# A change to a kernel

A Trainium2 kernel in raw Bass for eight cores. Each change is traced through the code before it is run; then its result is given, and at the end why.

## The inputs

From the reference program:

~~~python
D_MODEL = 1024
BATCH = 1
SEQ = 1024
DEPTH = 1
N_MEM = 256
MLSTM_HEADS = 4
MLSTM_HEAD_DIM = D_MODEL // 8
SB_HEADS = 4
SB_HEAD_DIM = D_MODEL // 16
MEM_HEADS = 4
MEM_HEAD_DIM = D_MODEL // 16
D_MLSTM = MLSTM_HEADS * MLSTM_HEAD_DIM
D_SB = SB_HEADS * SB_HEAD_DIM
D_MEMX = MEM_HEADS * MEM_HEAD_DIM
D_MIX = D_MLSTM + D_SB + D_MEMX
CONV_WIDTH = 4
CHUNK = 128
Q_BLOCK = 128
EPS = 1e-6
SPLIT_SIZES = (D_MLSTM,) * 5 + (MLSTM_HEADS, MLSTM_HEADS) + (D_SB,) * 4 + (D_MEMX,) * 2
D_IN = sum(SPLIT_SIZES)
kernel_name = "hybrid_mlstm_stickbreak_memxattn_layer"
_drawn_inputs = setup_inputs
def setup_inputs(seed: int = 0) -> dict:
    key = jax.random.key(seed)
    ks = jax.random.split(key, 16)
    f32 = jnp.float32
    nrm = lambda k, s: jax.random.normal(k, s, f32)
    return {
        "x": nrm(ks[0], (BATCH, SEQ, D_MODEL)),
        "mem": nrm(ks[1], (BATCH, N_MEM, D_MODEL)),
        "g_pre": 1.0 + 0.05 * nrm(ks[2], (D_MODEL,)),
        "w_in": nrm(ks[3], (D_MODEL, D_IN)) * D_MODEL ** -0.5,
        "conv_w": nrm(ks[4], (CONV_WIDTH, 2 * D_MLSTM)) * CONV_WIDTH ** -0.5,
        "conv_b": 0.01 * nrm(ks[5], (2 * D_MLSTM,)),
        "i_bias": 0.1 * nrm(ks[6], (MLSTM_HEADS,)),
        "f_bias": jnp.linspace(3.0, 6.0, MLSTM_HEADS, dtype=f32) + 0.1 * nrm(ks[7], (MLSTM_HEADS,)),
        "g_mlstm_head": 1.0 + 0.05 * nrm(ks[8], (D_MLSTM,)),
        "g_sb_head": 1.0 + 0.05 * nrm(ks[9], (D_SB,)),
        "g_mem_head": 1.0 + 0.05 * nrm(ks[10], (D_MEMX,)),
        "g_mem": 1.0 + 0.05 * nrm(ks[11], (D_MODEL,)),
        "w_mem_kv": nrm(ks[12], (D_MODEL, 2 * D_MEMX)) * D_MODEL ** -0.5,
        "w_out": nrm(ks[13], (D_MIX, D_MODEL)) * D_MIX ** -0.5,
        "g_post": 1.0 + 0.05 * nrm(ks[14], (D_MODEL,)),
    }
def setup_inputs(seed=0):
    import zlib
    import numpy as np
    out = dict(_drawn_inputs(seed))
    spreads = {}
    factors = {'conv_b': 21.575,
     'i_bias': 200.0,
     'g_mlstm_head': 15.199,
     'g_sb_head': 4.649,
     'g_mem_head': 4.639,
     'g_mem': 3.259}
    for name, (base, spread) in spreads.items():
        noise = np.random.default_rng([zlib.crc32(name.encode()), seed]).standard_normal(out[name].shape)
        drawn = base * np.exp(spread * noise) if base else spread * noise
        out[name] = __import__('jax').numpy.asarray(drawn.astype(out[name].dtype))
    for name, factor in factors.items():
        out[name] = (out[name] * factor).astype(out[name].dtype)
    return out
~~~

## The kernel

This version passes the check below. Parts that the changes do not touch are left out, as marked.

~~~python
from contextlib import ExitStack
import concourse.bass as bass
from concourse import mybir
ALU = mybir.AluOpType
ACT = mybir.ActivationFunctionType
AX_X = mybir.AxisListType.X
F32 = mybir.dt.float32
F32R = mybir.dt.float32r
BF16 = mybir.dt.bfloat16
NCORES = 8
P = 128
S = 1024
D = 1024
KT = D // P
NT = S // P
OWN = NT - 1
PRIOR = S - P
HALF = 512
NM = 256
H = 4
DH = 128
DA = 64
CW = 4
VW = DH + 1
HALO = 4
NQ = P + HALO
EPS = 1e-6
NEG = -1e30
C_QM, C_KM, C_VM, C_OM, C_ZM, C_IF = 0, 512, 1024, 1536, 2048, 2560
C_QS, C_KS, C_VS, C_ZS, C_QC, C_ZC = 2568, 2824, 3080, 3336, 3592, 3848
PT_CW, PT_CB, PT_GPRE, PT_GMEM, PT_GHEAD, N_PT = 0, 32, 40, 48, 56, 64
PW = 256
# ... lines 33 to 40 stand in the diff
             "z_m0": C_ZM, "z_m1": C_ZM + PW}
IN_PANELS = list(PANEL_COL)
# ... lines 43 to 53 stand in the diff
BANK |= {"q_sc": 0, "k_m00": 2, "k_m01": 3, "k_m10": 0, "k_m11": 1, "q_m0": 2, "q_m1": 3}
V_ORDER = [OWN] + list(range(OWN))
BANK |= {f"v_m0_{t}": n % 4 for n, t in enumerate(V_ORDER)}
BANK |= {"q_m2": 0, "q_m3": 1, "k_m20": 2, "k_m21": 3, "z_sc": 0, "k_m30": 2, "k_m31": 3}
BANK |= {f"v_m1_{t}": (1, 0, 2, 3)[n] for n, t in enumerate(V_ORDER[:4])}
BANK |= {"oz0": 1}
BANK |= {f"v_m1_{t}": (0, 2, 3)[n % 3] for n, t in enumerate(V_ORDER[4:])}
BANK |= {"oz1": 1, "out_b": 3, "out_a": 2}
GROUPS = list(BANK)
G = {name: n for n, name in enumerate(GROUPS)}
WARM_UP = 10
LOW = 2 * KT
WEIGHTS_STAY = [(0, i, k) for k in range(KT) for i in range(2)] + [(1, 0, k) for k in range(KT)]
WEIGHTS_MOVE = [(i, 0, k) for k in range(KT) for i in range(2)] + [(0, 1, k) for k in range(KT)]
PASSES = ((0, 0), (1, 0), (0, 1))
CONV = [("k", 0), ("k", 1), ("q", 0), ("q", 1), ("q", 2), ("q", 3), ("k", 2), ("k", 3)]
ROUNDS = [(0, 1), (2, 3), (4, 5), (6,)]
def hybrid_block(nc, x, x_t, gate_in, mem, mem_t, params, w_in, w_vs, w_mem, w_out, g_post, out):
    with ExitStack() as ctx:
# ... lines 73 to 109 left out
        panel_at("T", r_t, "wt")
        panel_at("K", r_kst, "wk")
        def home_of(name):
            return "VS" if name == "v_s" else HOME[name]
# ... lines 114 to 125 left out
        mt = place(again(r_kst), "mt", [P, 2, KT, NM], F32R)
        m_raw = place(again(r_kst, KT * NM * 4), "m_raw", [P, KT, NM])
        k_stack = place(again(r_kst), "k_stack", [P, H, S], F32R)
        xr_03 = place(again(r_t), "xr_03", [P, 4, D])
# ... lines 130 to 132 left out
        xr_45 = place(again(r_k), "xr_45", [P, 2, D])
# ... lines 134 to 139 left out
        xr_67 = place(again(r_v[0]), "xr_67", [P, 2, D])
        mraw = place(again(r_v[1]), "mraw", [P, 2, D])
        v_s = place(again(r_v[1]), "v_s", [P, NT, H * DA])
# ... lines 143 to 145 left out
        x_own, gpost = place(q, "x_own", [P, D]), place(q, "gpost", [P, D])
        rs_bc = place(again(r_bc), "rs_bc", [P, S])
        result = place(again(r_bc), "result", [P, D])
# ... lines 149 to 154 left out
        k_c = place(r_c, "k_c", [P, 2, NM])
# ... lines 156 to 167 left out
        rm_bc = place(q, "rm_bc", [P, NM])
# ... lines 169 to 175 left out
        gates = place(r_c, "gates", [P, D])
        r_gate["end"] = r_c["at"]
        q = again(r_gate)
        q_c = place(q, "q_c", [P, 2, P])
# ... lines 180 to 212 left out
        sso = place(r_c, "sso", [P, 2])
        rso = place(r_c, "rso", [P, 1])
        ps = ctx.enter_context(nc.psum_tensor("ps", [P, 8 * HALF], F32))
        def bank(b, n=HALF, off=0, parts=P):
            return ps[0:parts, b * HALF + off:b * HALF + off + n]
# ... lines 218 to 222 left out
        s_raw = {home: sem(f"s_raw_{home}") for home in ("S0", "S1", "S2", "T", "K", "H0", "H1", "H2")}
# ... lines 224 to 226 left out
        sq_act, sq_dve, means_ready, factors_ready, bc_done, bc_ready = (sem(n) for n in (
            "sq_act", "sq_dve", "means_ready", "factors_ready", "bc_done", "bc_ready"))
        norms_ready = sem("norms_ready")
        kc_copied, ks_copied, kc_scaled, ks_scaled, ks_high, ks_lowed = (sem(n) for n in (
            "kc_copied", "ks_copied", "kc_scaled", "ks_scaled", "ks_high", "ks_lowed"))
# ... lines 232 to 234 left out
        pj_done = sem("pj_done")
# ... lines 236 to 254 left out
        out_squared, res_ready = sem("out_squared"), sem("res_ready")
# ... lines 256 to 263 left out
        def release_of(name):
            return bank_free[BANK[name]], sum(BANK[n] == BANK[name] for n in GROUPS[:G[name] + 1])
# ... lines 266 to 280 left out
        def _(sp):
# ... lines 282 to 284 left out
            def panel(name, after=()):
                assert name == PANELS[len(fetched)], name
                before = [n for n in fetched if HOME[n] == HOME[name]]
                fetched.append(name)
                if before and before[-1] in LAST_USE:
                    sp.wait_ge(pj_done, G[LAST_USE[before[-1]]] + 1)
                src = (w_mem[("mem_k", "mem_v").index(name)] if name in ("mem_k", "mem_v") else w_vs if name == "v_s"
                       else w_out[int(name[3])] if name[:3] == "out" else w_in[IN_PANELS.index(name)])
                sp.dma_start(w_raw(name), src).then_inc(s_raw[HOME[name]], 16)
            for n in range(KT // 2):
                ks = slice(2 * n, 2 * n + 2)
                sp.dma_start(w_raw("k_s")[:, ks, :], w_in[IN_PANELS.index("k_s")][:, ks, :]).then_inc(s_ks[n], 16)
                sp.dma_start(x_raw[:, ks, 0:HALF], x_t[0][:, ks, :]).then_inc(s_xt[n], 16)
                if n == 0:
                    sp.dma_start(pt[:, :], params).then_inc(s_par, 16)
            fetched.append("k_s")
            for n in range(KT // 2):
                ks = slice(2 * n, 2 * n + 2)
                sp.dma_start(x_raw[:, ks, HALF:S], x_t[1][:, ks, :]).then_inc(s_xt[KT // 2 + n], 16)
            panel("mem_k")
# ... lines 305 to 312 stand in the diff
            panel("k_m0")
            panel("q_s")
            sp.wait_ge(sq_act, 2)
            sp.wait_ge(sq_dve, 2)
            panel("q_c")
            for h in range(H):
                sp.wait_ge(ks_lowed, h + 1)
                sp.dma_start(head_part(k_stack, h + 1)[:, h, :].bitcast(F32),
                             head_part(ks_low, h)[:, h // 2, :].bitcast(F32)).then_inc(ks_moved[h], 16)
            panel("v_m0")
            panel("q_m0")
            panel("k_m1")
            panel("q_m1")
# ... lines 326 to 334 stand in the diff
            sp.wait_ge(kv_done, len(ROUNDS))
            sp.wait_ge(n_done, 1)
            sp.dma_start(x_own[:, :], x[PRIOR:S, :]).then_inc(s_end, 16)
            sp.dma_start(gpost[:, :], bass.AP(g_post.tensor, 0, [[0, P], [1, D]])).then_inc(s_end, 16)
            panel("out2")
            panel("out3")
            sp.wait_ge(pj_done, G["v_m1_1"] + 1)
            panel("out0")
            sp.wait_ge(pj_done, G["v_m1_3"] + 1)
            panel("out1")
            for half in range(2):
                sp.wait_ge(res_ready, half + 1)
                cs = slice(HALF * half, HALF * half + HALF)
                sp.dma_start(out[:, cs], result[:, cs]).then_inc(s_result, 16)
            sp.wait_ge(s_result, 32)
        @block.gpsimd
        def _(pool):
# ... lines 352 to 372 left out
            lowered = []
            def low(name):
                assert name == LOW_POOL[len(lowered)], name
                lowered.append(name)
                pool.wait_ge(w_hi, HI_ORDER.index(name) + 1)
                raw, hi, lo = w_raw(name), w_part(name, 0), w_part(name, 1)
                for k in range(0, KT, PIECE):
                    ks = slice(k, k + PIECE)
                    ins = pool.tensor_tensor(lo[:, ks, :], raw[:, ks, :], hi[:, ks, :].bitcast(F32), ALU.subtract)
                ins.then_inc(w_lo, 1)
            low("v_s")
            low("k_m0")
            pool.wait_ge(bc_ready, 1)
            pool.wait_ge(ks_copied, 4)
            for m in range(2):
                for n in range(2):
# ... lines 389 to 410 stand in the diff
            low("out2")
            low("out0")
            low("out1")
        @block.tensor
        def _(pe):
            htp, mtp = (ht[:, 0], ht[:, 1]), (mt[:, 0], mt[:, 1])
            def wait_high(name):
                pe.wait_ge(w_hi, HI_ORDER.index(name) + 1)
            def wait_low(name):
                if name in LOW_DVE:
                    pe.wait_ge(w_lo_dve, LOW_DVE.index(name) + 1)
                else:
                    pe.wait_ge(w_lo, LOW_POOL.index(name) + 1)
            def open_group(name):
                before = [n for n in GROUPS[:G[name]] if BANK[n] == BANK[name]]
                if before:
                    pe.wait_ge(*release_of(before[-1]))
                return BANK[name]
            def product(dst, stat, move, passes, panel, first=0, end=3 * KT):
                for n in range(first, end):
# ... lines 431 to 437 left out
            def features(name, panel, a, tok, first=0, end=3 * KT, src=htp):
                if first == 0:
                    open_group(name)
                last = product(bank(BANK[name], tok.stop - tok.start),
                               lambda i, k: w_part(panel, i)[:, k, P * a:P * a + P],
                               lambda j, k: src[j][:, k, tok], WEIGHTS_STAY, panel, first, end)
                if end == 3 * KT:
                    last.then_inc(pj_done, 1)
                return last
            def tokens(name, panels, t, src=htp):
                open_group(name)
                for a, panel in enumerate(panels):
                    n = VSW if panel == "v_s" else PW
                    last = product(bank(BANK[name], n, PW * a), lambda i, k: src[i][:, k, P * t:P * t + P],
                                   lambda j, k: w_part(panel, j)[:, k, 0:n], WEIGHTS_MOVE, panel)
                last.then_inc(pj_done, 1)
            def token_part(name, panel, t, part):
                if part == 0:
                    open_group(name)
                last = product(bank(BANK[name], PW), lambda i, k: htp[i][:, k, P * t:P * t + P],
                               lambda j, k: w_part(panel, j)[:, k, :], WEIGHTS_MOVE, panel, KT * part, KT * part + KT)
                if part == 2:
                    last.then_inc(pj_done, 1)
# ... lines 461 to 464 left out
            for half in range(2):
                tok = slice(HALF * half, HALF * half + HALF)
# ... lines 467 to 471 left out
                        for a in range(2):
                            features(f"k_s{half}{a}", "k_s", a, tok, 2 * k, 2 * k + 2)
                    if n:
                        if half == 0:
                            pe.wait_ge(ks_lo, n)
                        for a in range(2):
                            features(f"k_s{half}{a}", "k_s", a, tok, LOW + 2 * n - 2, LOW + 2 * n)
                if half == 0:
                    pe.wait_ge(ks_lo, KT // 2)
                for a in range(2):
                    features(f"k_s{half}{a}", "k_s", a, tok, LOW + KT - 2)
            pe.wait_ge(m_lo, KT)
            for n in range(2):
                features(f"mem_k{n}", "mem_k", n, slice(0, NM), src=mtp)
            for t in range(2):
# ... lines 487 to 493 stand in the diff
                                         ident[:, :], start=True, stop=True)
                    last.then_inc(bc_done, 1)
            tokens("q_sc", ("q_s", "q_c"), OWN)
            def gate_sums():
                pe.wait_ge(lf_ready, 1)
                pe.wait_ge(consts_ready, 1)
                pe.matmul(bank(7, OWN * H, H), tri[:, 0, :], lf[:, 0:OWN, :], start=True, stop=False,
                          skip_group_check=True)
                pe.matmul(bank(7, OWN * H), ones[:, :], lf_behind[:, :, :], start=False, stop=False,
                          skip_group_check=True)
                pe.matmul(bank(7, H, NT * H), tri[:, 1, :], lf[:, OWN, :], start=False, stop=True,
                          skip_group_check=True).then_inc(sums_done, 1)
            def key_part(a, half, part):
                features(f"k_m{a}{half}", f"k_m{a // 2}", a % 2, slice(HALF * half, HALF * half + HALF), KT * part,
                         KT * part + KT)
# ... lines 509 to 528 left out
            def sb_scores(h):
# ... lines 530 to 537 left out
                for n in range(2):
                    keys = slice(HALF * n, HALF * n + HALF)
# ... lines 540 to 542 left out
                pe.matmul(bank(5, P, HALF - P), identb[:, :], maskb[:, :], start=False, stop=True).then_inc(z_done, 1)
# ... lines 544 to 553 left out
            def sb_values(h):
# ... lines 555 to 557 left out
                for t in range(NT):
                    last = pe.matmul(bank(7, DA, DA * h), share_of(h)[:, P * t:P * t + P],
                                     v_s[:, t, DA * h:DA * h + DA], start=(t == 0), stop=(t == NT - 1))
                last.then_inc(av_done, 1)
            def own_queries(m):
# ... lines 563 to 572 left out
                last.then_inc(pj_done, 1)
            def mem_scores():
# ... lines 575 to 577 left out
                for h in range(H):
                    last = pe.matmul(bank(4 + h % 2, NM, NM * (h // 2)), head_part(q_c, h)[:, h // 2, :],
                                     head_part(k_c, h)[:, h // 2, :], start=True, stop=True)
# ... lines 581 to 599 left out
            def own_scores(p):
# ... lines 601 to 607 left out
                for n, h in enumerate((2 * p, 2 * p + 1)):
# ... lines 609 to 622 left out
            def turn_keys(p, r):
# ... lines 624 to 631 left out
                for j, t in enumerate(ROUNDS[r]):
# ... lines 633 to 636 left out
            def add_state(p, r):
# ... lines 638 to 642 left out
                for j, t in enumerate(ROUNDS[r]):
# ... lines 644 to 655 left out
            def turn_sc():
                pe.wait_ge(y_sc, 1)
                for m in range(H):
                    last = pe.transpose(bank(6, P, P * m), gates[:, HALF + P * m:HALF + P * m + P], ident[:, :])
# ... lines 660 to 734 left out
            tokens("z_sc", ("z_s", "z_c"), OWN)
# ... lines 736 to 743 left out
            tokens("oz0", ("o_m0", "z_m0"), OWN)
# ... lines 745 to 760 left out
            tokens_of = lambda a, panel, first, end: product(
                bank(BANK["oz1"], PW, PW * a), lambda i, k: htp[i][:, k, PRIOR:S],
                lambda j, k: w_part(panel, j)[:, k, :], WEIGHTS_MOVE, panel, first, end)
            tokens_of(0, "o_m1", 0, LOW)
            inter(1)
            tokens_of(0, "o_m1", LOW, 3 * KT)
            tokens_of(1, "z_m1", 0, 3 * KT).then_inc(pj_done, 1)
            def y_part(k, i):
                return yt_sc[i][:, k - H, :] if k >= H else yt_m[k // 2][i][:, k % 2, :]
            def output_b(ks, first, last_of_all):
                for k in ks:
                    for n, (i, j) in enumerate(PASSES):
                        for a, panel in enumerate(("out2", "out3")):
                            ins = pe.matmul(bank(BANK["out_b"], PW, PW * a), y_part(k, i), w_part(panel, j)[:, k, :],
                                            start=(first and k == ks[0] and n == 0 and a == 0),
                                            stop=(last_of_all and k == ks[-1] and n == 2 and a == 1),
                                            skip_group_check=True)
                return ins
            def output_a(ks, first, last_of_all):
                for k in ks:
                    for n, (i, j) in enumerate(PASSES):
                        ins = pe.matmul(bank(BANK["out_a"]), y_part(k, i), htp[j][:, k, 0:HALF],
                                        start=(first and k == ks[0] and n == 0),
                                        stop=(last_of_all and k == ks[-1] and n == 2))
                return ins
            early = [4, 5, 6, 7, 0, 1]
            pe.wait_ge(yt_high, 2)
            pe.wait_ge(yt_low, 2)
            open_group("out_a")
            wait_low("out1")
# ... lines 791 to 798 stand in the diff
            output_a([2, 3], False, True).then_inc(pj_done, 1)
        @block.scalar
        def _(act):
            chain = Chain(act, self_act)
            def func(dst, src, f, **kwargs):
                return act.activation(dst, src, f, **kwargs)
            act.preload_act_table_set("natural_log_exp_and_others")
            raised = []
            def high(name):
                assert name == HI_ORDER[len(raised)], name
                raised.append(name)
                act.wait_ge(s_raw[HOME[name]], 16 * sum(HOME[n] == HOME[name] and n != "k_s"
                                                        for n in PANELS[:PANELS.index(name) + 1]))
                func(w_part(name, 0), w_raw(name), ACT.Copy).then_inc(w_hi, 1)
            def x_high(half, n):
                tok = slice(HALF * half, HALF * half + HALF)
                act.wait_ge(s_xt[KT // 2 * half + n], 16)
                for k in (2 * n, 2 * n + 1):
                    func(ht[:, 0, k, tok], x_raw[:, k, tok], ACT.Copy, scale=pt[:, PT_GPRE + k:PT_GPRE + k + 1]
                         ).then_inc(hi_done, 1)
            def copy_group(name, dst, n, copied, count):
                act.wait_ge(pj_done, G[name] + 1)
                func(dst, bank(BANK[name], n), ACT.Copy).then_inc(copied, 1)
                act.wait_ge(copied, count)
                act.sem_inc(bank_free[BANK[name]], 1)
            def squares(src, t):
                chain(func(ps[:, 4 * HALF:6 * HALF], src, ACT.Square, accum_out=ssx[:, t:t + 1]))
# ... lines 826 to 828 left out
                act.wait_ge(s_ks[n], 16)
                ks = slice(2 * n, 2 * n + 2)
                func(w_part("k_s", 0)[:, ks, :], w_raw("k_s")[:, ks, :], ACT.Copy).then_inc(ks_hi, 1)
                x_high(0, n)
            for n in range(KT // 2):
                x_high(1, n)
            high("mem_k")
            act.wait_ge(s_mt, 16)
            for k in range(KT):
                func(mt[:, 0, k, :], m_raw[:, k, :], ACT.Copy, scale=pt[:, PT_GMEM + k:PT_GMEM + k + 1]
                     ).then_inc(m_hi, 1)
            for a in range(2):
                copy_group(f"k_s0{a}", k_s[:, a, 0:HALF], HALF, ks_copied, a + 1)
            high("mem_v")
            for a in range(2):
                copy_group(f"k_s1{a}", k_s[:, a, HALF:S], HALF, ks_copied, a + 3)
# ... lines 845 to 855 stand in the diff
            squares(mraw[:, 0, :], NT)
            for n in range(2):
                copy_group(f"mem_v{n}", v_c[:, n, :], NM, kc_copied, n + 3)
            act.wait_ge(means_ready, 1)
            chain(func(rsx[:, :], rsx[:, :], ACT.Ln))
            func(rsx[:, :], rsx[:, :], ACT.Exp, scale=-0.5).then_inc(factors_ready, 1)
            high("k_m0")
            high("q_s")
            act.wait_ge(bc_done, 1)
            func(rs_bc[:, :], ps[:, 4 * HALF:6 * HALF], ACT.Copy).then_inc(bc_ready, 1)
            func(rm_bc[:, :], bank(6, NM), ACT.Copy).then_inc(bc_ready, 1)
            high("q_c")
            for h in range(H):
                act.wait_ge(ks_scaled, h // 2 + 1)
                func(head_part(k_stack, h)[:, h, :], head_part(k_s, h)[:, h // 2, :], ACT.Copy).then_inc(ks_high, 1)
            act.wait_ge(fabs_ready, 1)
            chain(func(fabs[:, :, :], fabs[:, :, :], ACT.Exp, scale=-1.0))
            func(fabs[:, :, :], fabs[:, :, :], ACT.Ln, bias=onec[:, :]).then_inc(fsoft, 1)
            own_rs = rsx[:, OWN:OWN + 1]
            act.wait_ge(pj_done, G["q_sc"] + 1)
            b = BANK["q_sc"]
            for i in range(2):
                func(q_twice[:, :, i, :], bank(b, PW).rearrange("p (h e) -> p h e", h=H), ACT.Copy, scale=own_rs)
            func(sq[:, 0:PW], bank(b, PW, PW), ACT.Copy, scale=own_rs).then_inc(qt_ready, 1)
# ... lines 880 to 883 left out
            func(q_c[:, :, :].rearrange("p m t -> p (m t)"), bank(4, PW), ACT.Copy).then_inc(q_ready, 1)
            high("v_m0")
            act.wait_ge(mx_ready, 1)
            for h in range(H):
                at_max = 2 * (h % 2) + h // 2
                c = func(pc[:, NM * h:NM * h + NM], bank(4 + h % 2, NM, NM * (h // 2)), ACT.Exp,
                         bias=nmx[:, at_max:at_max + 1], scale=DA ** -0.5, accum_out=sums[:, h:h + 1])
# ... lines 891 to 894 left out
            for h in range(H):
                c = func(dm[:, h, :], dm[:, h, :], ACT.Exp, bias=cols[:, NT + 1, h:h + 1])
            c.then_inc(d_ready, 1)
            act.preload_act_table_set("sigmoid_and_others")
            def conv_first(kind, a):
                src, first, dst, c = conv_tile(kind, a)
                act.wait_ge(cv_scaled, conv_no(kind, a))
                func(dst, src[:, first:], ACT.Identity, bias=pt[:, PT_CB + c:PT_CB + c + 1],
                     scale=pt[:, PT_CW + 3 * KT + c:PT_CW + 3 * KT + c + 1]).then_inc(cv_first, 1)
            def conv_sigmoid(kind, a):
                src, first, dst, c = conv_tile(kind, a)
                act.wait_ge(cv_sum, conv_no(kind, a))
                func(src[:, first:], dst, ACT.Sigmoid).then_inc(cv_sig, 1)
            z = ps[:, 4 * HALF:6 * HALF]
            def sb_keep(h):
# ... lines 910 to 912 left out
                func(keep_of(h)[:, :], z, ACT.Sigmoid, scale=-(DA ** -0.5)).then_inc(k_ready, 1)
            def sb_beta(h):
                if h:
                    act.wait_ge(t_done, 2 * h)
                func(beta[:, :], z, ACT.Sigmoid, scale=DA ** -0.5).then_inc(b_ready, 1)
            def copy_values(p, n, t):
                name = f"v_m{p}_{t}"
                act.wait_ge(pj_done, G[name] + 1)
                func(v_m[p][:, t, :, 0:DH], bank(BANK[name], PW).rearrange("p (h e) -> p h e", h=2), ACT.Copy,
                     scale=rsx[:, t:t + 1]).then_inc(v_ready[p], 1)
                act.wait_ge(v_ready[p], n + 1)
                act.sem_inc(bank_free[BANK[name]], 1)
            def turned_shares(part):
                act.wait_ge(p_turned, part + 1)
                func(pc_t[:, HALF * part:HALF * part + HALF], bank(6), ACT.Copy).then_inc(pct_ready, 1)
            def norm_factors(n, cs):
                act.preload_act_table_set("natural_log_exp_and_others")
                act.wait_ge(means_ready, n + 1)
                chain(func(means[:, cs], means[:, cs], ACT.Ln))
                func(means[:, cs], means[:, cs], ACT.Exp, scale=-0.5).then_inc(norms_ready, 1)
            def turned_high(n, dst, width, first):
                act.wait_ge(yt_done, n)
                for m in range(width // P):
                    c = func(dst[0][:, m, :], bank(6, P, P * m), ACT.Copy,
                             scale=pt[:, PT_GHEAD + first + m:PT_GHEAD + first + m + 1])
# ... lines 938 to 941 left out
            sb_keep(1)
            turned_shares(1)
            high("q_m0")
            sb_beta(1)
            sb_keep(2)
            conv_first("k", 0)
            sb_beta(2)
            sb_keep(3)
            sb_beta(3)
            conv_sigmoid("k", 0)
            conv_first("k", 1)
            act.wait_ge(mem_sums_done, 1)
            for n, t in enumerate(V_ORDER[:2]):
                copy_values(0, n, t)
            conv_sigmoid("k", 1)
# ... lines 957 to 970 stand in the diff
            high("v_m1")
            conv_first("q", 2)
# ... lines 973 to 979 stand in the diff
            conv_sigmoid("k", 2)
            norm_factors(1, slice(0, 2 * H + 2))
            act.preload_act_table_set("sigmoid_and_others")
            high("z_m0")
            high("o_m1")
            conv_first("k", 3)
            copy_values(1, 0, V_ORDER[0])
            turned_high(1, yt_sc, HALF, H)
            copy_values(1, 1, V_ORDER[1])
            conv_sigmoid("k", 3)
            for n, t in enumerate(V_ORDER[2:4]):
                copy_values(1, n + 2, t)
            high("z_m1")
            def gate_sigmoid(p):
                act.wait_ge(pj_done, G[f"oz{p}"] + 1)
                if p:
                    act.wait_ge(z_gated, 1)
                func(og[:, :], bank(BANK[f"oz{p}"]), ACT.Sigmoid, scale=own_rs).then_inc(oz_sig, 1)
            gate_sigmoid(0)
            copy_values(1, 4, V_ORDER[4])
            high("out2")
            copy_values(1, 5, V_ORDER[5])
            high("out3")
            turned_high(2, yt_m[0], PW, 0)
            copy_values(1, 6, V_ORDER[6])
            high("out0")
            copy_values(1, 7, V_ORDER[7])
            high("out1")
# ... lines 1008 to 1018 stand in the diff
            chain = Chain(dve, self_dve)
            def squares(src, t):
                chain(dve.scalar_tensor_tensor(out=ps[:, 6 * HALF:8 * HALF], in0=src, scalar=1.0, in1=src, op0=ALU.mult,
                                               op1=ALU.mult, accum_out=ssx[:, t:t + 1]))
                dve.sem_inc(sq_dve, 1)
            def x_low(half, n):
                tok = slice(HALF * half, HALF * half + HALF)
                for k in (2 * n, 2 * n + 1):
                    dve.wait_ge(hi_done, KT * half + k + 1)
                    dve.scalar_tensor_tensor(out=ht[:, 1, k, tok], in0=x_raw[:, k, tok],
                                             scalar=pt[:, PT_GPRE + k:PT_GPRE + k + 1],
                                             in1=ht[:, 0, k, tok].bitcast(F32), op0=ALU.mult, op1=ALU.subtract
                                             ).then_inc(lo_done, 1)
            lowered = []
            def low(name):
                assert name == LOW_DVE[len(lowered)], name
                lowered.append(name)
                dve.wait_ge(w_hi, HI_ORDER.index(name) + 1)
                dve.tensor_tensor(w_part(name, 1), w_raw(name), w_part(name, 0).bitcast(F32), ALU.subtract
                                  ).then_inc(w_lo_dve, 1)
# ... lines 1039 to 1047 left out
            low("mem_k")
# ... lines 1049 to 1053 left out
            low("mem_v")
# ... lines 1055 to 1060 left out
            dve.wait_ge(s_x[1], 16)
            squares(xr_45[:, 1, :], 5)
            dve.wait_ge(s_x[2], 16)
            squares(xr_67[:, 1, :], 7)
            dve.wait_ge(s_mem, 16)
            squares(mraw[:, 1, :], NT + 1)
            dve.wait_ge(sq_act, 5)
            dve.tensor_scalar(rsx[:, :], ssx[:, :], 1.0 / D, EPS, ALU.mult, ALU.add).then_inc(means_ready, 1)
            dve.wait_ge(factors_ready, 1)
            def low_part_of_keys(h):
                dve.wait_ge(ks_high, h + 1)
                dve.tensor_tensor(head_part(ks_low, h)[:, h // 2, :], head_part(k_s, h)[:, h // 2, :],
                                  head_part(k_stack, h)[:, h, :].bitcast(F32), ALU.subtract).then_inc(ks_lowed, 1)
            for t in range(NT):
                dve.wait_ge(pj_done, G[f"v_s{t}"] + 1)
                b = BANK[f"v_s{t}"]
# ... lines 1077 to 1082 stand in the diff
            def per_head(t):
                return t.unsqueeze(2).broadcast_to([P, NT, H])
            dve.wait_ge(s_gate, 16)
            chain(dve.tensor_tensor(gt[:, :, :], gt[:, :, :], gbias.unsqueeze(1).broadcast_to([P, NT, 2 * H]), ALU.add))
            i_pre, f_pre = gt[:, :, 0:H], gt[:, :, H:2 * H]
            dve.scalar_tensor_tensor(out=fabs[:, :, :], in0=f_pre, scalar=-1.0, in1=f_pre, op0=ALU.mult, op1=ALU.max
                                     ).then_inc(fabs_ready, 1)
            chain(dve.tensor_scalar(okneg[:, :], ok, -1.0, -NEG, ALU.add, ALU.mult))
            chain(dve.tensor_tensor(la[:, :, :], i_pre, per_head(ok), ALU.mult))
            chain(dve.tensor_tensor(la[:, :, :], la[:, :, :], per_head(okneg[:, :]), ALU.add))
            dve.wait_ge(fsoft, 1)
            chain(dve.scalar_tensor_tensor(out=lf[:, :, :], in0=f_pre, scalar=0.0, in1=fabs[:, :, :], op0=ALU.min,
                                           op1=ALU.subtract))
            chain(dve.tensor_tensor(lf[:, :, :], lf[:, :, :], per_head(ok), ALU.mult))
            dve.wait_ge(consts_ready, 1)
            for h in range(H):
                ins = dve.tensor_tensor_scan(lf_behind[:, ::-1, h], ones[:, 0:OWN], lf[:, OWN - 1::-1, h], 0.0,
                                             ALU.mult, ALU.add)
# ... lines 1101 to 1103 left out
            chain(dve.tensor_tensor(prior, prior, bank(7, OWN * H, H).rearrange("p (t h) -> p t h", h=H), ALU.add))
# ... lines 1105 to 1118 left out
            chain(dve.tensor_reduce(mx[:, :], ps[:, 4 * HALF:6 * HALF].rearrange("p (h m) -> p h m", h=H), AX_X,
# ... lines 1120 to 1129 left out
            dve.tensor_tensor(dm[:, :, :], bank(7).rearrange("p (h t) -> p h t", h=H),
                              maskd[:, :].unsqueeze(1).broadcast_to([P, H, P]), ALU.add).then_inc(dm_masked, 1)
            def conv_scale(kind, a):
                src = conv_tile(kind, a)[0]
                if kind == "q":
                    b = BANK[f"q_m{a}"]
                    dve.wait_ge(pj_done, G[f"q_m{a}"] + 1)
                    chain(dve.tensor_copy(q_lo[:, :], bank(b, NQ, NQ)))
                    chain(dve.tensor_tensor(src, bank(b, NQ), q_lo[:, :], ALU.add))
                    dve.sem_inc(bank_free[b], 1)
                    dve.tensor_tensor(src, src, rs_bc[:, PRIOR - HALO:S], ALU.mult).then_inc(cv_scaled, 1)
                else:
                    b = BANK[f"k_m{a}0"]
                    dve.wait_ge(pj_done, G[f"k_m{a}1"] + 1)
                    dve.tensor_tensor(src, ps[:, b * HALF:b * HALF + S], rs_bc[:, :], ALU.mult).then_inc(cv_scaled, 1)
# ... lines 1145 to 1147 left out
            def conv_taps(kind, a):
                src, first, dst, c = conv_tile(kind, a)
                width = S if kind == "k" else NQ
                dve.wait_ge(cv_first, conv_no(kind, a))
                for j in (2, 1, 0):
# ... lines 1153 to 1155 left out
                    ins = dve.scalar_tensor_tensor(out=o, in0=src[:, max(first - back, 0):width - back], scalar=w,
                                                   in1=o, op0=ALU.mult, op1=ALU.add)
# ... lines 1158 to 1160 left out
            def conv_gate(kind, a):
                src, first, dst, c = conv_tile(kind, a)
                dve.wait_ge(cv_sig, conv_no(kind, a))
                dve.scalar_tensor_tensor(out=dst, in0=dst, scalar=DH ** -0.5 if kind == "k" else 1.0,
                                         in1=src[:, first:], op0=ALU.mult, op1=ALU.mult).then_inc(cv_out, 1)
# ... lines 1166 to 1174 left out
            def sb_turned(h, part):
# ... lines 1176 to 1178 left out
                dve.tensor_copy(share_of(h)[:, HALF * part:HALF * part + HALF], bank(6)).then_inc(t_copied, 1)
# ... lines 1180 to 1214 left out
            chain(dve.tensor_reduce(ss8[:, :], ob, AX_X, ALU.add))
            chain(dve.tensor_tensor(ss8[:, :], ss8[:, :], r8[:, :], ALU.mult))
            chain(dve.tensor_tensor(ss8[:, :], ss8[:, :], r8[:, :], ALU.mult))
            chain(dve.tensor_scalar(ss8[:, :], ss8[:, :], 1.0 / DA, EPS, ALU.mult, ALU.add))
# ... lines 1219 to 1245 left out
            def pair_sums(p):
                hs = slice(2 * p, 2 * p + 2)
                dve.wait_ge(inter_done, p + 1)
                for n in range(2):
                    h = 2 * p + n
                    ins = dve.scalar_tensor_tensor(out=ns[:, h, :], in0=bank(7, VW, VW * n),
                                                   scalar=cols[:, OWN, h:h + 1], in1=ns[:, h, :], op0=ALU.mult,
                                                   op1=ALU.add)
# ... lines 1254 to 1261 left out
                chain(dve.tensor_reduce(ss4[:, hs], y3, AX_X, ALU.add))
                chain(dve.tensor_tensor(ss4[:, hs], ss4[:, hs], r4[:, hs], ALU.mult))
                chain(dve.tensor_tensor(ss4[:, hs], ss4[:, hs], r4[:, hs], ALU.mult))
                dve.tensor_scalar(ss4[:, hs], ss4[:, hs], 1.0 / DH, EPS, ALU.mult, ALU.add).then_inc(means_ready, 1)
# ... lines 1266 to 1269 left out
            def gate_pair(p):
                b = BANK[f"oz{p}"]
# ... lines 1272 to 1286 left out
            def turned_low(n, dst, width, first):
                dve.wait_ge(yt_high, n)
                for m in range(width // P):
                    ins = dve.scalar_tensor_tensor(out=dst[1][:, m, :], in0=bank(6, P, P * m),
                                                   scalar=pt[:, PT_GHEAD + first + m:PT_GHEAD + first + m + 1],
# ... lines 1292 to 1311 left out
            chain(dve.scalar_tensor_tensor(out=gates[:, HALF:D], in0=bank(BANK["z_sc"]), scalar=own_rs,
                                           in1=gates[:, HALF:D], op0=ALU.mult, op1=ALU.mult))
            dve.sem_inc(bank_free[BANK["z_sc"]], 1)
# ... lines 1315 to 1320 left out
            dve.tensor_tensor(gates[:, HALF:D], gates[:, HALF:D], os_[:, :, :].rearrange("p h e -> p (h e)"), ALU.mult
# ... lines 1322 to 1326 left out
            turned_low(1, yt_sc, HALF, H)
            weighted_keys(1, 0)
            gate_pair(0)
            pair_factors(0)
            pair_out(0)
            weighted_keys(1, 1)
            weighted_keys(1, 2)
            turned_low(2, yt_m[0], PW, 0)
            weighted_keys(1, 3)
            decayed_scores(1)
            low("out3")
            first_values(1)
            state_copy(1)
            pair_sums(1)
            gate_pair(1)
            pair_factors(1)
# ... lines 1343 to 1354 stand in the diff
                dve.scalar_tensor_tensor(out=result[:, cs], in0=result[:, cs], scalar=rso[:, :], in1=x_own[:, cs],
                                         op0=ALU.mult, op1=ALU.add).then_inc(res_ready, 1)
def kernel(**inputs):
    import numpy as np
    import concourse.bacc as bacc
    from concourse.bass_utils import run_bass_kernel_spmd
    nc = bacc.Bacc("TRN2", target_bir_lowering=False, num_devices=1)
    f32 = mybir.dt.float32
    whole = np.ascontiguousarray
    def panels(w, cols, n):
        return whole(np.stack([w.reshape(KT, P, w.shape[1])[:, :, c:c + n].transpose(1, 0, 2) for c in cols]))
    def columns(a):
        return a.reshape(-1, P).T
    x = whole(inputs["x"])[0]
    mem = whole(inputs["mem"])[0]
    w_in = inputs["w_in"]
    g_head = np.concatenate([inputs[n] for n in ("g_mlstm_head", "g_sb_head", "g_mem_head")])
    w_vs = np.concatenate([panels(w_in, [C_VS], PW)[0], panels(w_in, [C_IF], GW)[0]], axis=2)
    shared = {
        "in_mem": mem,
        "in_mem_t": whole(mem.T.reshape(KT, P, NM).transpose(1, 0, 2)),
# ... lines 1376 to 1380 left out
        "in_w_out": panels(inputs["w_out"], range(0, D, PW), PW),
        "in_g_post": whole(inputs["g_post"]),
    }
    bias = np.concatenate([inputs["i_bias"], inputs["f_bias"]])
    maps = []
    for c in range(NCORES):
        own_x = np.zeros((S, D), x.dtype)
# ... lines 1388 to 1390 left out
        gate_in[:, NT:] = bias
        turned = own_x.T.reshape(KT, P, 2, HALF).transpose(2, 1, 0, 3)
# ... lines 1393 to 1396 left out
    args.append(nc.dram_tensor("out", (P, D), f32, kind="ExternalOutput").ap())
# ... lines 1398 to 1400 left out
~~~

## The check

Each version is built for the chip and then run in the instruction-level simulator with its race detector on. The run must end, and the outputs must be finite and agree with the reference within bounds. A version can fail by a data race, a semaphore race, a deadlock, NaN or inf, wrong values, a read of memory that it has not written, or a refusal by the build. The simulator fills memory that was never written with NaN and refuses most reads of bytes that still belong to an earlier tile.

## Change 1, to the kernel above

~~~diff
--- before.py
+++ after.py
@@ -33,8 +33,8 @@
 GW = 2 * H
 VSW = PW + GW
 HOME = {"k_s": "S0", "mem_k": "S1", "mem_v": "S2", "v_s": "S0", "k_m0": "S1", "q_s": "S2", "q_c": "T", "v_m0": "S0",
-        "q_m0": "S2", "k_m1": "S1", "q_m1": "S2", "z_c": "K", "o_m0": "T", "v_m1": "S0", "z_s": "S2", "z_m0": "K",
-        "o_m1": "S2", "z_m1": "S1", "out2": "T", "out3": "K", "out0": "H0", "out1": "H1"}
+        "q_m0": "S2", "k_m1": "S1", "q_m1": "S2", "z_c": "K", "z_s": "T", "v_m1": "S0", "o_m0": "S2", "z_m0": "K",
+        "o_m1": "T", "z_m1": "S1", "out2": "S2", "out3": "K", "out0": "H0", "out1": "H1"}
 PANELS = list(HOME)
 PANEL_COL = {"k_s": C_KS, "q_s": C_QS, "q_c": C_QC, "k_m0": C_KM, "k_m1": C_KM + PW, "q_m0": C_QM, "q_m1": C_QM + PW,
              "z_s": C_ZS, "z_c": C_ZC, "v_m0": C_VM, "v_m1": C_VM + PW, "o_m0": C_OM, "o_m1": C_OM + PW,
@@ -43,11 +43,11 @@
 LAST_USE = {"k_s": "k_s11", "mem_k": "mem_k1", "mem_v": "mem_v1", "v_s": "v_s7", "k_m0": "k_m11", "q_s": "q_sc",
             "q_m0": "q_m1", "v_m0": "v_m0_6", "k_m1": "k_m31", "q_m1": "q_m3", "z_s": "z_sc", "z_c": "z_sc",
             "o_m0": "oz0", "z_m0": "oz0"}
-HI_ORDER = ["mem_k", "mem_v", "v_s", "k_m0", "q_s", "q_c", "v_m0", "q_m0", "k_m1", "z_c", "q_m1", "o_m0", "v_m1",
-            "z_s", "z_m0", "o_m1", "z_m1", "out2", "out3", "out0", "out1"]
-LOW_POOL = ["v_s", "k_m0", "q_s", "q_c", "v_m0", "q_m0", "k_m1", "z_c", "q_m1", "o_m0", "v_m1", "z_s", "z_m0", "o_m1",
+HI_ORDER = ["mem_k", "mem_v", "v_s", "k_m0", "q_s", "q_c", "v_m0", "q_m0", "k_m1", "q_m1", "z_c", "z_s", "v_m1",
+            "o_m0", "z_m0", "o_m1", "z_m1", "out2", "out3", "out0", "out1"]
+LOW_POOL = ["v_s", "k_m0", "q_c", "v_m0", "q_m0", "k_m1", "q_m1", "z_c", "z_s", "v_m1", "o_m0", "z_m0", "o_m1",
             "z_m1", "out2", "out0", "out1"]
-LOW_DVE = ["mem_k", "mem_v", "out3"]
+LOW_DVE = ["mem_k", "mem_v", "q_s", "out3"]
 PIECE = 2
 BANK = {"k_s00": 0, "k_s01": 1, "k_s10": 2, "k_s11": 3, "mem_k0": 0, "mem_k1": 1, "mem_v0": 2, "mem_v1": 3}
 BANK |= {f"v_s{t}": t % 4 for t in range(NT)}
@@ -305,8 +305,8 @@
             sp.dma_start(m_raw[:, :, :], mem_t).then_inc(s_mt, 16)
             panel("mem_v")
             sp.dma_start(xr_03[:, :, :], x3[:, 0:4, :]).then_inc(s_x[0], 16)
+            panel("v_s")
             sp.dma_start(xr_45[:, :, :], x3[:, 4:6, :]).then_inc(s_x[1], 16)
-            panel("v_s")
             sp.dma_start(xr_67[:, :, :], x3[:, 6:8, :]).then_inc(s_x[2], 16)
             sp.dma_start(mraw[:, :, :], mem3).then_inc(s_mem, 16)
             sp.dma_start(gate_par[:, :], gate_in).then_inc(s_gate, 16)
@@ -326,9 +326,9 @@
             sp.wait_ge(z_done, H)
             panel("z_c")
             sp.wait_ge(av_done, H)
+            panel("z_s")
+            panel("v_m1")
             panel("o_m0")
-            panel("v_m1")
-            panel("z_s")
             panel("z_m0")
             panel("o_m1")
             panel("z_m1")
@@ -389,22 +389,21 @@
                     ks = slice(HALF * n, HALF * n + HALF)
                     ins = pool.tensor_tensor(k_s[:, m, ks], k_s[:, m, ks], rs_bc[:, ks], ALU.mult)
                 ins.then_inc(ks_scaled, 1)
+            low("q_c")
             pool.wait_ge(bc_ready, 2)
             pool.wait_ge(factors_ready, 1)
             pool.wait_ge(kc_copied, 4)
             pool.tensor_tensor(k_c[:, :, :], k_c[:, :, :], rm_bc[:, :].unsqueeze(1).broadcast_to([P, 2, NM]), ALU.mult)
             pool.tensor_tensor(v_c[:, :, :], v_c[:, :, :], rsx[:, NT:NT + 2].unsqueeze(2).broadcast_to([P, 2, H * DA]),
                                ALU.mult).then_inc(kc_scaled, 1)
-            low("q_s")
-            low("q_c")
             low("v_m0")
             low("q_m0")
             low("k_m1")
+            low("q_m1")
             low("z_c")
-            low("q_m1")
+            low("z_s")
+            low("v_m1")
             low("o_m0")
-            low("v_m1")
-            low("z_s")
             low("z_m0")
             low("o_m1")
             low("z_m1")
@@ -487,7 +486,7 @@
                 tokens(f"mem_v{t}", ("mem_v",), t, mtp)
             for t in range(NT):
                 tokens(f"v_s{t}", ("v_s",), t)
-                if t == 3:
+                if t == 2:
                     pe.wait_ge(factors_ready, 1)
                     for m in range(NT + 2):
                         last = pe.matmul(bank(4 + m // 4, P, P * (m % 4)), rsx[:, m:m + 1].broadcast_to([P, P]),
@@ -791,8 +790,9 @@
             output_a(early, True, False)
             open_group("out_b")
             wait_low("out3")
-            output_b(early, True, False)
+            output_b(early[:4], True, False)
             turn_m(1)
+            output_b(early[4:], False, False)
             pe.wait_ge(yt_high, 3)
             pe.wait_ge(yt_low, 3)
             output_b([2, 3], False, True).then_inc(pj_done, 1)
@@ -845,11 +845,11 @@
             act.wait_ge(s_x[0], 16)
             squares(xr_03[:, 0, :], 0)
             squares(xr_03[:, 2, :], 2)
+            for n in range(2):
+                copy_group(f"mem_k{n}", k_c[:, n, :], NM, kc_copied, n + 1)
             high("v_s")
             act.wait_ge(s_x[1], 16)
             squares(xr_45[:, 0, :], 4)
-            for n in range(2):
-                copy_group(f"mem_k{n}", k_c[:, n, :], NM, kc_copied, n + 1)
             act.wait_ge(s_x[2], 16)
             squares(xr_67[:, 0, :], 6)
             act.wait_ge(s_mem, 16)
@@ -957,14 +957,14 @@
             high("k_m1")
             for n, t in enumerate(V_ORDER[2:4]):
                 copy_values(0, n + 2, t)
+            high("q_m1")
             high("z_c")
-            high("q_m1")
             for n, t in enumerate(V_ORDER[4:6]):
                 copy_values(0, n + 4, t)
             conv_first("q", 0)
             conv_first("q", 1)
             copy_values(0, 6, V_ORDER[6])
-            high("o_m0")
+            high("z_s")
             copy_values(0, 7, V_ORDER[7])
             conv_sigmoid("q", 0)
             conv_sigmoid("q", 1)
@@ -973,7 +973,7 @@
             conv_first("q", 3)
             conv_sigmoid("q", 2)
             conv_sigmoid("q", 3)
-            high("z_s")
+            high("o_m0")
             conv_first("k", 2)
             act.wait_ge(pj_done, G["z_sc"] + 1)
             func(gates[:, HALF:D], bank(BANK["z_sc"]), ACT.Sigmoid, scale=own_rs).then_inc(zsc_sig, 1)
@@ -1008,11 +1008,12 @@
             gate_sigmoid(1)
             norm_factors(2, slice(2 * H + 2, 3 * H))
             turned_high(3, yt_m[1], PW, 2)
-            for n, name in enumerate(("out_b", "out_a")):
-                act.wait_ge(pj_done, G[name] + 1)
-                func(bank(4 + n), bank(BANK[name]), ACT.Square, accum_out=sso[:, n:n + 1]).then_inc(out_squared, 1)
-            act.wait_ge(means_ready, 4)
-            chain(func(rso[:, :], rso[:, :], ACT.Ln))
+            act.wait_ge(pj_done, G["out_b"] + 1)
+            func(bank(4), bank(BANK["out_b"]), ACT.Square, accum_out=sso[:, 0:1]).then_inc(out_squared, 1)
+            act.wait_ge(pj_done, G["out_a"] + 1)
+            chain(func(bank(5), bank(BANK["out_a"]), ACT.Square, accum_out=sso[:, 1:2]))
+            act.wait_ge(means_ready, 3)
+            chain(func(rso[:, :], sso[:, 1:2], ACT.Ln, scale=1.0 / D, bias=sso[:, 0:1]))
             func(rso[:, :], rso[:, :], ACT.Exp, scale=-0.5).then_inc(norms_ready, 1)
         @block.vector
         def _(dve):
@@ -1077,6 +1078,8 @@
                 dve.tensor_scalar(gt[:, t, :], bank(b, GW, PW), rsx[:, t:t + 1], None, ALU.mult)
                 chain(dve.tensor_scalar(v_s[:, t, :], bank(b, PW), rsx[:, t:t + 1], None, ALU.mult))
                 dve.sem_inc(bank_free[b], 1)
+                if t == 2:
+                    low("q_s")
                 if t in (5, 6):
                     low_part_of_keys(2 * (t - 5))
                     low_part_of_keys(2 * (t - 5) + 1)
@@ -1343,12 +1346,12 @@
             pair_out(1)
             turned_low(3, yt_m[1], PW, 2)
             dve.wait_ge(s_end, 32)
-            for n, (name, first) in enumerate((("out_b", HALF), ("out_a", 0))):
-                dve.wait_ge(out_squared, n + 1)
+            dve.wait_ge(out_squared, 1)
+            dve.tensor_scalar(sso[:, 0:1], sso[:, 0:1], 1.0 / D, EPS, ALU.mult, ALU.add).then_inc(means_ready, 1)
+            for name, first in (("out_b", HALF), ("out_a", 0)):
+                dve.wait_ge(pj_done, G[name] + 1)
                 chain(dve.tensor_tensor(result[:, first:first + HALF], bank(BANK[name]), gpost[:, first:first + HALF],
                                         ALU.mult))
-            chain(dve.tensor_tensor(rso[:, :], sso[:, 0:1], sso[:, 1:2], ALU.add))
-            dve.tensor_scalar(rso[:, :], rso[:, :], 1.0 / D, EPS, ALU.mult, ALU.add).then_inc(means_ready, 1)
             dve.wait_ge(norms_ready, 3)
             for half in range(2):
                 cs = slice(HALF * half, HALF * half + HALF)
~~~

### Trace

1. Diff, in order.
 - HOME: z_s moves to T, o_m0 to S2, o_m1 to T, out2 to S2.
 - HI_ORDER, LOW_POOL and LOW_DVE are reordered; q_s becomes a DVE low part.
 - SP: `panel("v_s")` precedes xr_45; later order is z_s, v_m1, o_m0.
 - Pool: `low("q_c")` precedes the k_c/v_c scaling; `low("q_s")` is gone.
 - PE: the factor broadcast (banks 4 to 6) comes after t == 2; output_b is split around `turn_m(1)`.
 - ACT: mem_k copies come earlier; the highs are reordered; the tail is rewritten (sso, rso, out_squared, means_ready).
 - DVE: `low("q_s")` at t == 2; the tail is rewritten (sso, result, banks 3 and 2).

2. Do the lists match the calls? ACT issues v_m0, q_m0, k_m1, q_m1, z_c, z_s, v_m1, o_m0, z_m0, o_m1, z_m1, out2, out3, out0, out1, which is HI_ORDER. Pool issues v_s, k_m0, q_c, v_m0, q_m0, k_m1, q_m1, z_c, z_s, v_m1, o_m0, z_m0, o_m1, z_m1, out2, out0, out1, equal to LOW_POOL. DVE issues mem_k, mem_v, q_s, out3. SP follows HOME's order. The assertions hold.

3. Are home reuses guarded?
 - z_s into T follows q_c, which has no LAST_USE, but `sp.wait_ge(av_done, H)` stands before it as it did for o_m0, after q_sc in PE order.
 - o_m1 into T waits for z_sc.
 - o_m0 into S2 waits for q_m3, and out2 into S2 waits for oz0.
 - `high` counts on T give 16, 32, 48; on S2, out2 is the sixth load (mem_v, q_s, q_m0, q_m1, o_m0, out2), 96.
 The placements of small late tiles are left out, so nothing is charged to aliasing with S2 after oz1.

4. Can the DVE's `low("q_s")` deadlock? It waits for w_hi 5. ACT reaches `high("q_s")` after factors_ready and `high("k_m0")`, which need SP loads gated by mem_k1 and mem_v1, both before v_s on PE. None needs the DVE's v_s trip 3. The S2 low bytes were last read by mem_v1, and the q_s load waited for that. PE's wait_low selects w_lo_dve >= 3 for q_s and 4 for out3. This closes.

5. Does the broadcast at t == 2 block? factors_ready needs the means, which need all squares: no group v_s3 or later. Trips 0, 1 and 2 use banks 0, 1 and 2, released by mem_k0, mem_k1 and mem_v0 copies that come before ACT's wait for means. Banks 4 to 6 were last written by the squares, finished before factors_ready. No cycle appears.

6. Pool's `low("q_c")` needs ACT's `high("q_c")`, which needs bc_done and SP's q_c load, gated by sq_act 2 and sq_dve 2. Pool has already raised ks_scaled to 2 there. ACT therefore gets to ks_high, and the DVE's trips 5 and 6 can proceed. The later kc_scaled is consumed only by mem scores as far as printed.

7. Moving the mem_k copies earlier: they wait for pj_done of mem_k0 and mem_k1, produced from ACT and DVE work already issued; counts 1, 2 then 3, 4 on kc_copied remain in order. The v_s load ahead of xr_45 only waits for k_s11, which does not need xr_45.

8. output_b: ks 4..7 start once at k = 4 in bank 3, then `turn_m(1)` fills bank 6, then ks 0, 1, then 2, 3 with stop. Another bank's start flag clears only its own bank's bits, as the Trainium skill's PSUM page states for zero regions. yt_high 2 and yt_low 2 are waited for before part 0, 1. The sum is intact.

9. ACT's tail: `act.wait_ge(means_ready, 3)` then Ln with `bias=sso[:, 0:1]`. What is the count at that moment? DVE increments: the rsx means make 1; `pair_sums(0)` ends with then_inc, making 2; `pair_sums(1)` makes 3. This fits `norm_factors(1, ...)` waiting for 2 and `norm_factors(2, ...)` waiting for 3. The ss8 tensor_scalar is in a `chain`, with no increment to means_ready. The new sso tensor_scalar makes 4, and the old tail indeed waited for 4.

10. So the wait for 3 was already met by `norm_factors(2, ...)` on the same engine. What else orders the DVE's in-place write of sso[:, 0:1] before ACT's read of it? out_squared runs ACT to DVE. pj_done of out_a comes from PE, which waits for nothing from that DVE instruction. The chain covers only ACT's own work. Nothing orders the write and the read. In time, the DVE write probably lands while PE still computes out_a, so the value may come out right, but the accesses are unordered.

11. Bank 2: ACT does `act.wait_ge(pj_done, G["out_a"] + 1)` then Square reading bank(2). DVE does `dve.wait_ge(pj_done, G[name] + 1)` then tensor_tensor reading bank(2). The old DVE wait `out_squared, n + 1` is gone for out_a; out_squared only reaches 1. Both engines wake on the same PE increment and read all 128 partitions of one bank. The PSUM page counts ScalarE read against VectorE read in one bank and quadrant as a collision. For out_b the wait for out_squared 1 keeps the DVE off bank 3 until ACT has finished.

12. The operands are legal otherwise: bias is a [P, 1] SBUF pointer and each DVE instruction has at most one PSUM tensor. The formula is Ln(s1/D + s0/D + EPS), correct when s0 was rescaled. The final result waits for norms_ready 3, so rso itself is ordered.

13. Weighing: the panel rotation, the queues and the counts close. Two tail faults remain, both of the race kind and independent of data: the stale count 3 leaving sso[:, 0:1] unordered on every schedule, and concurrent reads of bank 2. Numbers would likely be right, so the forecast is that the race detector reports it.

Verdict before the run: it fails with a data race (chance of passing: 4 in 100).

### Result

The version failed with a data race.

~~~text
PsumBankConflict: PSUM bank conflict (core 0): DVE READ(ps) and the earlier Activation READ(ps) both use PSUM bank 2, partitions 0-31, and nothing orders them: the earlier instruction is Activation instruction #145 and engine DVE is only synchronized with Activation instructions through #144.
Prior Instruction I-2489 : ACT Activation wait:S[pj_done]>=50 out=[dt.float32@ps_set+2560:[[4096, 128], [1, 512]], dt.float32@sso_149_set+1:[[2, 128], [1, 1]]] in=[dt.float32@ps_set+1024:[[4096, 128], [1, 512]], 0, 1, 0] func=ActivationFunctionType.Square  update:S[self_act]++1
Current Instruction I-2984 : DVE TensorTensor wait:S[pj_done]>=50 out=[dt.float32@result_96_set:[[1024, 128], [1, 512]]] in=[dt.float32@ps_set+1024:[[4096, 128], [1, 512]], dt.float32@gpost_94_set:[[1024, 128], [1, 512]]] op=AluOpType.mult  update:S[self_dve]++1
~~~

## Trying a fix

Step 11 found it: I-2489 is the out_a Square and I-2984 the `gpost` product, both at `pj_done` 50, reading offset 1024, bank 2. The DVE needs `out_squared` 2. Step 10's stale `means_ready` 3 is mended to 4 as well.

~~~diff
--- before.py
+++ after.py
@@ -1012,6 +1012,7 @@
             func(bank(4), bank(BANK["out_b"]), ACT.Square, accum_out=sso[:, 0:1]).then_inc(out_squared, 1)
             act.wait_ge(pj_done, G["out_a"] + 1)
-            chain(func(bank(5), bank(BANK["out_a"]), ACT.Square, accum_out=sso[:, 1:2]))
-            act.wait_ge(means_ready, 3)
+            func(bank(5), bank(BANK["out_a"]), ACT.Square, accum_out=sso[:, 1:2]).then_inc(out_squared, 1)
+            act.wait_ge(out_squared, 2)
+            act.wait_ge(means_ready, 4)
             chain(func(rso[:, :], sso[:, 1:2], ACT.Ln, scale=1.0 / D, bias=sso[:, 0:1]))
             func(rso[:, :], rso[:, :], ACT.Exp, scale=-0.5).then_inc(norms_ready, 1)
@@ -1349,6 +1350,6 @@
             dve.wait_ge(out_squared, 1)
             dve.tensor_scalar(sso[:, 0:1], sso[:, 0:1], 1.0 / D, EPS, ALU.mult, ALU.add).then_inc(means_ready, 1)
-            for name, first in (("out_b", HALF), ("out_a", 0)):
-                dve.wait_ge(pj_done, G[name] + 1)
+            for n, (name, first) in enumerate((("out_b", HALF), ("out_a", 0))):
+                dve.wait_ge(out_squared, n + 1)
                 chain(dve.tensor_tensor(result[:, first:first + HALF], bank(BANK[name]), gpost[:, first:first + HALF],
                                         ALU.mult))
~~~

The second Square now raises `out_squared` to 2, and the DVE reads bank 2 only after it. ACT's own wait for 2 replaces the chain before Ln, and `means_ready` 4 orders the scaled `sso[:, 0:1]`. The fourth increment needs only `out_squared` 1, so no cycle arises. It also follows ACT's earlier waits for 2 and 3. The remaining risk is a fault that the stopped run did not reach, and little code follows this point. Chance of passing: 91 in 100.

The patched version passed the check.

The patched version passed the check; it was not run on a chip. The patch cures the reported conflict, giving up only the overlap of the two bank 2 reads. Step 10's wait was changed in the same try, so no run tested either mend alone. The forecast's "needs only `out_squared` 1" is false: `dve.wait_ge(s_end, 32)` stands before that increment too. Those loads depend on nothing in this tail, so no cycle follows.

## Why change 1 failed

The deciding rule is in the message and in the Trainium skill's PSUM page: two engines on one bank and quadrant must be ordered, reads included. Before the change the DVE loop waited `out_squared, n + 1`, so each multiply followed its Square. A chip can be harmed: for overlapping reads the page measured `PSUM_COLLISION` and mostly wrong data. Whether this pair overlaps on every run was not tried.

The trace in hindsight. The forecast before change 1's run was right, and step 11 decided it.

Step 10's second fault, `act.wait_ge(means_ready, 3)` before the read of `sso[:, 0:1]`, is not named by the message. The code supports it: the count 3 is already met before the tail. The patched version waits for 4, but no run had that wait at 3 with bank 2 ordered, so the results leave this fault unconfirmed.

Steps 3, 6 and 7 rested partly on left-out lines, and steps 3 and 6 say so. Step 10's guess at timing was not measured, and step 13's that the numbers would likely be right does not hold on a chip where the two reads overlap.

Step 2 is wrong where it says that its list for ACT is `HI_ORDER`: the list leaves out the first six names, `mem_k` to `q_c`. The printed calls issue those in order too, so its conclusion holds.

To carry over. When a tail is rewritten so that two engines start from one producer's semaphore instead of one after the other, check whether both touch the same PSUM bank in the same 32-partition quadrant, reads included. Also recount each changed wait threshold against the increments already made before it.
